# A change to a kernel

A Trainium2 kernel in Tile. Each change is traced through the code before it is run; then its result is given, and at the end why.

## The inputs

From the reference program:

~~~python
D_MODEL = 1024
BATCH = 1
SEQ = 2048
DEPTH = 1
HEAD_DIM = 64
N_HEADS_SB = 4
N_HEADS_GM = 4
N_HEADS_RW = 4
N_HEADS_FX = 4
W_SB = N_HEADS_SB * HEAD_DIM
W_GM = N_HEADS_GM * HEAD_DIM
W_RW = N_HEADS_RW * HEAD_DIM
W_FX = N_HEADS_FX * HEAD_DIM
D_MIX = W_SB + W_GM + W_RW + W_FX
BLOCK_Q = 128
CHUNK = 128
RW_DECAY_LORA = 64
RW_AAA_LORA = 64
RW_GATE_LORA = 128
SB_COLS = 3 * W_SB
GM_COLS = 2 * W_GM
RW_COLS = 3 * W_RW + RW_DECAY_LORA + RW_AAA_LORA + RW_GATE_LORA
FX_COLS = 3 * W_FX + N_HEADS_FX
D_IN_PROJ = SB_COLS + GM_COLS + RW_COLS + FX_COLS
N_EXPERT_GROUPS = 4
EXPERTS_PER_GROUP = 8
N_EXPERTS = N_EXPERT_GROUPS * EXPERTS_PER_GROUP
TOP_K = 2
EXPERT_HIDDEN = 512
MOE_BLOCK = 128
RMS_EPS = 1e-6
LN_EPS = 1e-5
GN_EPS = 64e-5
L2_EPS = 1e-12
kernel_name = 'hymba_style_sb_gmlp_rwkv7_fox_hiermoe'
~~~

The reference program's inputs, by name, type and shape:

~~~text
x: float32 [1, 2048, 1024]
norm1_g: float32 [1, 1024]
w_in: float32 [1, 1024, 3076]
gm_w_s: float32 [1, 4, 128, 128]
gm_b: float32 [1, 4, 128]
rw_mu: float32 [1, 1024]
rw_w0: float32 [1, 256]
rw_w2: float32 [1, 64, 256]
rw_a0: float32 [1, 256]
rw_a2: float32 [1, 64, 256]
rw_g2: float32 [1, 128, 256]
rw_k_k: float32 [1, 256]
rw_k_a: float32 [1, 256]
rw_r_k: float32 [1, 4, 64]
rw_gn_w: float32 [1, 256]
rw_gn_b: float32 [1, 256]
fx_b_f: float32 [1, 4]
w_out: float32 [1, 1024, 1024]
norm2_g: float32 [1, 1024]
router_group_w: float32 [1, 1024, 4]
router_group_b: float32 [1, 4]
router_expert_w: float32 [1, 1024, 32]
router_expert_b: float32 [1, 32]
exp_w_gate: float32 [1, 32, 1024, 512]
exp_w_up: float32 [1, 32, 1024, 512]
exp_w_down: float32 [1, 32, 512, 1024]
final_norm_g: float32 [1024]
~~~

## The kernel

This version passes the check below. Parts that the changes do not touch are left out, as marked.

~~~python
from contextlib import ExitStack
import concourse.bass as bass
import concourse.tile as tile
from concourse import mybir
from concourse._compat import with_exitstack
from concourse.ap import dram_disjoint_views
F32 = mybir.dt.float32
F32R = mybir.dt.float32r
BF = mybir.dt.bfloat16
I32 = mybir.dt.int32
AF = mybir.ActivationFunctionType
OP = mybir.AluOpType
AX = mybir.AxisListType
PSUM = bass.MemoryType.PSUM
T = 2048
D = 1024
KD = 8
# ... lines 18 to 20 left out
HD = 64
# ... lines 22 to 24 left out
    return bass.AP(tensor=ap.tensor, offset=ap.offset + offset, ap=pattern)
# ... lines 26 to 28 left out
        self.ident = pool.tile([128, 128], F32, name="ident")
        nc.gpsimd.memset(self.ident, 1.0)
        nc.gpsimd.affine_select(self.ident, self.ident, pattern=[[-1, 128]], compare_op=OP.is_equal,
                                fill=0.0, base=0, channel_multiplier=1)
# ... lines 33 to 46 left out
def rsqrt_small(nc, pool, v, shape, tag, y=None):
    i = pool.tile(shape, I32, name=f"ri{tag}")
    if y is None:
        y = pool.tile(shape, F32, name=f"ry{tag}")
    w = pool.tile(shape, F32, name=f"rw{tag}")
    nc.vector.tensor_scalar(i, v.bitcast(I32), 1, None, op0=OP.logical_shift_right)
    nc.vector.tensor_scalar(y.bitcast(I32), i, -1.0, float(0x5f3759df), op0=OP.mult, op1=OP.add)
    for _ in range(3):
        nc.vector.scalar_tensor_tensor(w, y, -0.5, v, op0=OP.mult, op1=OP.mult)
        nc.vector.tensor_mul(w, w, y)
        nc.vector.scalar_tensor_tensor(y, w, 1.5, y, op0=OP.add, op1=OP.mult)
    return y
# ... lines 59 to 66 left out
        xp = ctx.enter_context(tc.tile_pool(name="a_x", bufs=5))
        ep = ctx.enter_context(tc.tile_pool(name="a_e", bufs=4))
        hp = {j: ExitStack() for j in range(4)}
        hps = {j: hp[j].enter_context(tc.tile_pool(name=f"a_h{j}", bufs=1)) for j in range(3, -1, -1)}
        ps = ctx.enter_context(tc.tile_pool(name="a_ps", bufs=5, space=PSUM))
        gate = ExitStack()
# ... lines 73 to 76 left out
        ss = sp.tile([128, NT, 2], F32, name="ss")
        v = sp.tile([128, NT], F32, name="v")
        rs = sp.tile([128, NT], F32, name="rs")
        rb = sp.tile([128, T], F32, name="rb")
        lo, hi = [], []
        def raw():
            return xp.tile([128, 512], F32, name="raw", tag="raw")
# ... lines 84 to 89 left out
        def part(j, k0):
            for k in (k0, k0 + 1):
                xt = raw()
                nc.sync.dma_start(xt, xT[k * 128:(k + 1) * 128, j * 512:(j + 1) * 512])
                g = gcol[:, k:k + 1]
                nc.scalar.activation(hi[j][:, k], xt, AF.Copy, scale=g)
                nc.vector.scalar_tensor_tensor(lo[j][:, k], xt, g, hi[j][:, k].bitcast(F32), op0=OP.mult, op1=OP.subtract)
# ... lines 97 to 110 left out
        def weights(c0, n, steps=None):
# ... lines 112 to 228 left out
        nc.scalar.activation(a, a, AF.Exp, scale=-1.0)
        nc.scalar.activation(a, a, AF.Ln, bias=1.0)
# ... lines 231 to 251 left out
        s2 = ep.tile([128, 512], F32, name="e").rearrange("p (i g c) -> p i g c", i=2, c=HD)
# ... lines 253 to 272 left out
def attention(tc, K, ctx, sT, sV, cumD, mixT):
    nc = tc.nc
    cp = ctx.enter_context(tc.tile_pool(name="at_c", reuse_waits="tile", bufs=1))
    hp = ctx.enter_context(tc.tile_pool(name="at_h", reuse_waits="tile", bufs=5))
    rp = ctx.enter_context(tc.tile_pool(name="at_r", reuse_waits="tile", bufs=2))
    sp = ctx.enter_context(tc.tile_pool(name="at_s", reuse_waits="tile", bufs=12))
    tp = ctx.enter_context(tc.tile_pool(name="at_t", reuse_waits="tile", bufs=3))
    op = ctx.enter_context(tc.tile_pool(name="at_o", reuse_waits="tile", bufs=2))
    ps = ctx.enter_context(tc.tile_pool(name="at_ps", reuse_waits="tile", bufs=4, space=PSUM))
    po = ctx.enter_context(tc.tile_pool(name="at_po", reuse_waits="tile", bufs=1, space=PSUM))
    cq = cp.tile([128, NT, NH], F32, name="cq")
    with nc.allow_non_contiguous_dma(reason="small"):
        for h in range(NH):
            nc.sync.dma_start(cq[:, :, h], cumD[h].rearrange("(i p) -> p i", p=128))
    def bank():
        return ps.tile([128, 512], F32, name="bk", tag="bk")
    class Head:
        def __init__(self, h, sb):
# ... lines 291 to 294 left out
            if sb:
                self.vc = cp.tile([64, NT], F32, name="vc", bufs=2)
                with nc.allow_non_contiguous_dma(reason="small"):
                    nc.sync.dma_start(self.vc, dram(sV, 127 * 516 + self.v0, [[1, HD], [128 * 516, NT]]))
        def load(self, c):
            h, t0 = self.h, c * 512
            raw = rp.tile([128, 512], F32, name="raw", tag="raw")
            for s in range(2):
# ... lines 303 to 315 stand in the diff
            if self.sb:
                u = rp.tile([128, 4, HD], F32, name="u")
# ... lines 318 to 364 left out
            bias = tp.tile([128, 1], F32, name="bias")
# ... lines 366 to 374 left out
        def weigh(self, b, p, S, o, first, last):
# ... lines 376 to 384 left out
            for e in range(2):
                j = 2 * p + e
                x0, x1, o0 = (256, 384, 128) if top and e else (256 * e, 256 * e + 256, 0)
                nc.tensor.matmul(o[64 * e:64 * e + 64, o0:256], self.v[j // 4][:, j % 4], tq[:, x0:x1],
                                 start=first, stop=last, skip_group_check=True)
        def out(self, b, o, rq):
            ol = op.tile([64, 256], F32, name="ol")
            oo = op.tile([64, 256], F32, name="oo")
            if b:
                nc.scalar.activation(ol, o[64:128], AF.Copy)
            else:
                nc.vector.memset(ol[:, 0:128], 0.0)
                nc.scalar.activation(ol[:, 128:256], o[64:128, 128:256], AF.Copy)
            if self.sb:
                for a in range(2):
                    s = slice(a * 128, a * 128 + 128)
                    nc.vector.scalar_tensor_tensor(oo[:, s], o[0:64, s], self.vc[:, 2 * b + a:2 * b + a + 1], ol[:, s],
                                                   op0=OP.add, op1=OP.add)
            else:
                t = bank()
                for a in range(2):
                    nc.tensor.transpose(t[:, a * 128:a * 128 + 128], rq[:, a:a + 1].to_broadcast([128, 128]), K.ident)
                nc.vector.tensor_add(oo, o[0:64], ol)
                nc.vector.tensor_mul(oo, t[0:64, 0:256], oo)
            r0 = (0 if self.sb else 768) + self.h * HD
            nc.sync.dma_start(mixT[r0:r0 + HD, b * 256:b * 256 + 256], oo)
        def block(self, b):
            S = [{}, {}]
            rq = None if self.sb else tp.tile([128, 2], F32, name="rq")
            o = []
            def weigh(p, first, last):
                if first:
                    o.append(po.tile([128, 256], F32, name="o"))
# ... lines 418 to 445 left out
    for sb in (True, False):
# ... lines 447 to 461 left out
CK = 128
# ... lines 463 to 469 left out
        def fill(name, shape, dt=F32, v=0.0):
# ... lines 471 to 484 left out
        self.bones = fill("bones", [128, 128], F32, 1.0)
# ... lines 486 to 517 left out
        self.one = fill("one", [128, CK], F32, 1.0)
# ... lines 519 to 530 left out
def rwkv(tc, K, R, ctx, sT, prm, mixT):
    nc = tc.nc
    def pool(name, bufs, **kw):
        return ctx.enter_context(tc.tile_pool(name=name, bufs=bufs, side="right", reuse_waits="tile", **kw))
    cp = pool("rw_c", 1)
    mp = pool("rw_m", 2)
    pp = pool("rw_p", 1)
    xp = pool("rw_x", 1)
    qp = pool("rw_q", 2)
    ps = pool("rw_ps", 3, space=PSUM)
    Q = 512
    QC = Q // CK
    def bank(shape):
        return ps.tile(shape, F32, name="bk", tag="bk")
# ... lines 545 to 548 left out
    def scaled(name, src, s):
        t = cp.tile(list(src.shape), F32, name=name)
        nc.vector.tensor_scalar(t, src, s, None, op0=OP.mult)
        return t
    mu = load("mu", prm["mu"], [128, 8])
    om = cp.tile([128, 8], F32, name="om")
# ... lines 555 to 562 left out
        rkb.append(cp.tile([128, 128], F32, name=f"rkb{c}"))
# ... lines 564 to 569 left out
    gb = cp.tile([128, 2], F32, name="gb")
# ... lines 571 to 574 left out
    def ch(t):
        return t.rearrange("p (c t) -> p c t", t=CK)
    def mixed(dst, row, q):
        raw = xp.tile([128, Q + 1], F32, name="raw", bufs=2)
        r0 = 1024 + row * 128
        if q == 0:
            nc.vector.memset(raw[:, 0:1], 0.0)
            nc.sync.dma_start(raw[:, 1:], sT[r0:r0 + 128, 0:Q])
# ... lines 583 to 596 stand in the diff
        nc.vector.tensor_copy(e, y[:, :, :, None].to_broadcast([128, QC, 2, HD]))
        yield
# ... lines 599 to 602 left out
    def prep(q, c, lora, out):
        cs = slice(c * 128, c * 128 + 128)
        v1 = {n: t[:, c:c + 1] for n, t in vec.items()}
        ar = qp.tile([128, QC, 2, CK], F32, name="ar")
        bk = qp.tile([128, QC, 2, CK], F32, name="bkt")
# ... lines 608 to 610 left out
        sq = pp.tile([128, Q], F32, name="sq")
        nc.scalar.activation(sq, k, AF.Square, scale=v1["k_k"])
# ... lines 613 to 615 left out
        p1 = bank([128, Q])
        nc.tensor.matmul(p1, w2a2[0:64, cs], lora[0:64], start=True, stop=True)
        nc.scalar.activation(th, p1, AF.Tanh, bias=v1["w0"], scale=0.5)
        yield
        p2 = bank([128, Q])
        nc.tensor.matmul(p2, w2a2[64:128, cs], lora[64:128], start=True, stop=True)
        nc.scalar.activation(a, p2, AF.Tanh, bias=v1["a0"], scale=0.5)
# ... lines 623 to 633 left out
        nc.scalar.activation(em, mid, AF.Exp, scale=KAPPA / 2)
        nc.scalar.activation(ms, mid[:, 0:1], AF.Exp, scale=-KAPPA / 2)
        nc.scalar.activation(dd, dd, AF.Exp, scale=-KAPPA / 2)
        yield
        e1, e2 = th, ec
        nc.scalar.activation(e1, ec, AF.Exp, scale=-KAPPA / 2)
        nc.scalar.activation(e2, ec, AF.Exp, scale=KAPPA / 2)
# ... lines 641 to 646 left out
        nc.gpsimd.tensor_mul(k, t, k)
        nc.vector.scalar_tensor_tensor(a, a, 1.0, kk, op0=OP.add, op1=OP.mult)
        nc.vector.scalar_tensor_tensor(ar[:, :, 0, 1:CK], ch(kk)[:, :, 1:CK], -2.0, ch(e1)[:, :, 0:CK - 1],
                                       op0=OP.mult, op1=OP.mult)
        nc.vector.scalar_tensor_tensor(ar[:, :, 0, 0], ch(kk)[:, :, 0], -2.0, em, op0=OP.mult, op1=OP.mult)
        nc.vector.tensor_mul(ar[:, :, 1, :], ch(r), ch(e1))
        nc.vector.tensor_mul(bk[:, :, 0, :], ch(a), ch(e2))
        nc.vector.tensor_mul(bk[:, :, 1, :], ch(k), ch(e2))
        nc.gpsimd.tensor_mul(r, r, k)
        yield
        p3 = bank([128, Q])
        nc.tensor.matmul(p3, rkb[c], r, start=True, stop=True)
        bon = pp.tile([128, Q], F32, name="bon", bufs=2)
        nc.vector.tensor_mul(bon, p3, vT)
        out.extend([ar, bk, vT, bon, ms, dd])
    def group(q, c, g, ar, bk, vT, ms, dd, y, Ms):
        S = R.sets[g]
        for _ in range(2 * g):
            yield
        c0 = 2 * g
        tA = bank([128, 2, 2, 128])
        tB = bank([128, 2, 2, 128])
        for i in range(2):
            nc.tensor.transpose(tA[:, i, 0], ar[:, c0 + i, 0], K.ident)
            nc.tensor.transpose(tA[:, i, 1], bk[:, c0 + i, 0], K.ident)
# ... lines 672 to 682 left out
        for s in range(2):
            hs = slice(s * HD, s * HD + HD)
            p1 = bank([128, 2, 2, 128])
            p2 = bank([128, 2, 2, 128])
            for i in range(2):
                nc.tensor.matmul(p1[:, i], bk[hs, c0 + i, 0], ar[hs, c0 + i], start=True, stop=True)
            for i in range(2):
                nc.tensor.matmul(p2[:, i], bk[hs, c0 + i, 1], ar[hs, c0 + i], start=True, stop=True)
            nc.vector.copy_predicated(S["bd32"][:, s], bc(R.up32, 2), p1[:, :, 0])
            for h in range(2):
                nc.scalar.activation(S["od"][64 * h:64 * h + 32, s, :, h], p1[64 * h:64 * h + 32, :, 0, 64 * h + 32:64 * h + 64], AF.Copy)
            nc.scalar.activation(blk[:, s], p1[0:64, :, 0, 64:128], AF.Copy)
            nc.vector.copy_predicated(S["rbT"][:, s], bc(R.upd, 2), p1[:, :, 1])
# ... lines 696 to 703 left out
        for b in range(4):
            bs = slice(b * 32, b * 32 + 32)
# ... lines 706 to 708 left out
        nc.gpsimd.tensor_scalar(xc, bc(R.r32, 4), 1.0, 0.0, op0=OP.mult, op1=OP.add)
# ... lines 710 to 815 left out
        sq = pp.tile([128, Q], F32, name="sq")
# ... lines 817 to 842 left out
    def start(q, c, ms):
        if q:
            M = mp.tile([128, HD], F32, name=f"M{c}")
# ... lines 846 to 855 left out
    units = [(q, c) for q in range(4) for c in range(2)]
    sh, cur, last = [], [], None
    interleave(front(0, 0, sh, cur))
    yield
    gp = pool("rw_g", 2)
    R.buffers(tc, pool("rw_b", 1))
    yield
    for n, (q, c) in enumerate(units):
        ar, bk, vT, bon, ms, dd, sg = cur
        start(q, c, ms)
        y = pp.tile([128, Q], F32, name="y", bufs=2)
        nxt = []
        jobs = [group(q, c, g, ar, bk, vT, ms, dd, y, Ms) for g in range(QC // 2)]
        if last:
# ... lines 870 to 875 left out
        last, cur = (q, c, y, bon, sg), nxt
    interleave(post(*last))
NE = 32
NG = 4
NL = NE + NG
CAP = T
# ... lines 882 to 893 stand in the diff
    nc.gpsimd.memset(t, 0)
    nc.gpsimd.memset(t[:, :, 1], T)
# ... lines 896 to 898 left out
    src = t[:, None].to_broadcast([128, n, 64, 4])
# ... lines 900 to 903 left out
def out_weights(tc, ctx, rp, w_out):
    nc = tc.nc
    def pool(name, bufs, **kw):
        return ctx.enter_context(tc.tile_pool(name=name, bufs=bufs, side="right", reuse_waits="tile", **kw))
    cp = pool("c_c", 1)
# ... lines 909 to 915 left out
        r = rp.tile([128, D], F32, name="wr", tag="wr")
        nc.sync.dma_start(r, w_out[k * 128:(k + 1) * 128, :])
        nc.scalar.activation(wh[:, k], r, AF.Copy)
        eng = nc.gpsimd if k % 2 else nc.vector
        eng.tensor_sub(wl[:, k], r, wh[:, k].bitcast(F32))
    return cp, ep, mp, ps, wh, wl
def out_proj(tc, K, ahead, pre, mixT, x, g2b, wr, br, xacc, h2D, table, gtab, sel, meta, early):
    nc = tc.nc
    cp, ep, mp, ps, wh, wl = pre
    with ExitStack() as ctx:
        hp = ctx.enter_context(tc.tile_pool(name="c_h", reuse_waits="tile", bufs=2))
        sp = ctx.enter_context(tc.tile_pool(name="c_s", reuse_waits="tile", bufs=2))
        pt = ctx.enter_context(tc.tile_pool(name="c_pt", reuse_waits="tile", bufs=2, space=PSUM))
        pl = ctx.enter_context(tc.tile_pool(name="c_pl", reuse_waits="tile", bufs=1, space=PSUM))
        gb = cp.tile([128, D], F32, name="gb")
# ... lines 931 to 974 left out
            ss = sp.tile([128, 1], F32, name="ss")
# ... lines 976 to 1031 left out
            rp = pl.tile([128, 2, NL], F32, name="rp")
# ... lines 1033 to 1054 left out
def sort_slots(tc, K, cp, ps, hp, cnt, base, desc, table, out, meta, early):
    nc = tc.nc
    one = K.ident[0:NE, 0:NE]
# ... lines 1058 to 1086 left out
    sel = cp.tile([1, 4, NE], F32, name="self")
# ... lines 1088 to 1091 left out
    nc.vector.tensor_scalar(sel[:, 1], sel[:, 1], 0.0, None, op0=OP.max)
    nc.vector.scalar_tensor_tensor(sel[:, 2], sel[:, 0], float(CAP), c, op0=OP.mult, op1=OP.add)
    nc.vector.tensor_reduce(st[:, 0:1], sel[:, 1], AX.X, OP.max)
# ... lines 1095 to 1100 stand in the diff
    pc = ps.tile([NE, 1], F32, name="rp")
    early.marks.append(nc.tensor.matmul(pc, scr, v[:, 0:1], start=True, stop=True))
    nc.vector.tensor_scalar(pick, pc, float(CAP // MC), None, op0=OP.mult)
    recs = hp[0].tile([128, KD, 128], F32, name="hT")[0:NE].bitcast(I32).rearrange("p a b -> p (a b)").rearrange("p (c f) -> p c f", f=4)
    nc.gpsimd.indirect_dma_start(out=recs.rearrange("p c f -> p (c f)"), out_offset=None,
                                 in_=table[0:NE * CAP].rearrange("(e c) f -> e (c f)", c=MC),
                                 in_offset=bass.IndirectOffsetOnAxis(ap=pick, axis=0))
# ... lines 1108 to 1114 left out
        src = f[:, 1 + i, 128:192]
# ... lines 1116 to 1129 left out
        self.gate = pool.tile([128, NE], F32, name="l_gate", bufs=1)
# ... lines 1131 to 1145 left out
class Early:
    def __init__(self, tc, pool, table, h2D):
        self.nc, self.pool, self.table, self.h2D = tc.nc, pool, table, h2D
    def load(self, cnt):
# ... lines 1150 to 1152 left out
        self.first = pool.tile([1, 1], F32, name="c0", bufs=1)
        nc.vector.tensor_scalar(self.first, cnt[0:1, 0:1], 128.0, None, op0=OP.min)
        self.row = pool.tile([1, 1], I32, name="r0", bufs=1)
        nc.vector.tensor_copy(self.row, self.first)
        self.marks = []
        self.X = gather_rows(nc, pool, self.h2D[0:CUT * 128 + 128], self.m[:, 0:1])
    def turn(self, K, pt):
        nc = self.nc
        self.xt = self.pool.tile([128, KD, 128], F32, name="X", tag="X")
        for c in range(2):
            t = pt.tile([128, 4, 128], F32, name="t")
            for k in range(4):
                nc.tensor.transpose(t[:, k], self.X[:, (4 * c + k) * 128:(4 * c + k) * 128 + 128], K.ident)
            nc.scalar.activation(self.xt[:, 4 * c:4 * c + 4], t, AF.Copy)
# ... lines 1167 to 1213 stand in the diff
            for nm, r in raw.items():
                h = hp.tile(list(r.shape), F32R, name="wh", tag="wh")
                if after is not None:
# ... lines 1217 to 1221 left out
        class Meta:
            def __init__(self, s, m, acc):
                self.acc, self.m = acc, m
                self.tok, self.dst, self.gate = lists.tok[:, 0, s:s + 1], lists.tok[:, 1, s:s + 1], lists.gate[:, s:s + 1]
                if m:
                    self.otok = lists.otok[0:m, s:s + 1]
                    self.odst = lists.odst[m][:, s:s + 1]
                    self.ogate = lists.ogate[m][m:2 * m, s:s + 1]
            def gather(self):
                self.X = gather_rows(nc, early.pool, h2D, self.tok)
            def gather_over(self):
                self.X2 = xp.tile([64, D], F32, name="X2", bufs=1)[0:self.m]
                nc.gpsimd.indirect_dma_start(out=self.X2, out_offset=None, in_=h2D,
                                             in_offset=bass.IndirectOffsetOnAxis(ap=self.otok, axis=0))
        class Rows(Meta):
            def __init__(self, row, acc):
# ... lines 1238 to 1241 left out
                ds = xp.tile([64, 1], I32, name="do", bufs=1)
                nc.vector.tensor_scalar(ds, d[:, 1:2], 2.0, lists.half[32], op0=OP.mult, op1=OP.add)
                self.otok, self.odst, self.ogate = d[0:32, 0:1], ds, d.bitcast(F32)[32:64, 2:3]
                self.gather_over()
        class Main:
            def __init__(self, M):
# ... lines 1248 to 1255 stand in the diff
                        nc.tensor.transpose(t[:, k], X[:, (4 * c + k) * 128:(4 * c + k) * 128 + 128], K.ident)
                    split(nc, t, self.xh[:, 4 * c:4 * c + 4], self.xl[:, 4 * c:4 * c + 4])
                self.g = ps.tile([128, FH], F32, name="pg", bufs=1)
                self.u = ps.tile([128, FH], F32, name="pu", bufs=1)
            def up(self, w, c):
                for o in range(4):
                    k = 4 * c + o
                    for p, nm in ((self.g, "g"), (self.u, "u")):
                        h, l, _ = w[nm, k // 2]
                        nc.tensor.matmul(p, self.xh[:, k], h[:, k % 2], start=(k == 0), stop=False)
                        nc.tensor.matmul(p, self.xh[:, k], l[:, k % 2], start=False, stop=False)
                    for p, nm in ((self.g, "g"), (self.u, "u")):
# ... lines 1268 to 1275 stand in the diff
                for k in range(4):
                    nc.tensor.transpose(t[:, k], s[:, k * 128:k * 128 + 128], K.ident)
# ... lines 1278 to 1281 left out
            def down(self, w, c):
                for k in (2 * c, 2 * c + 1):
                    h, l, _ = w["d", k]
                    for i, (a, src) in enumerate(((self.hh, h), (self.hh, l), (self.hl, h))):
# ... lines 1286 to 1297 stand in the diff
                self.ds, self.gate = early.m[:, 1:2], early.m.bitcast(F32)[:, 2:3]
                self.xt, self.n = early.xt, 0
# ... lines 1300 to 1308 left out
                        self.n += 1
            def turn(self):
# ... lines 1311 to 1317 stand in the diff
                for k in (2 * c, 2 * c + 1):
                    for b in range(2):
                        nc.tensor.matmul(self.q[b], self.ht[:, k], w["d", k][2][:, 0, b * 512:b * 512 + 512],
                                         start=(k == 0), stop=(k == 3))
        class Over:
# ... lines 1323 to 1353 left out
                s = xp.tile([128, FH], F32, name="s2")
# ... lines 1355 to 1378 left out
            def done(self):
                n = 2 * self.m
                y = xp.tile([128, 512], F32, name="y2", bufs=1)[0:n]
                if self.m == 64:
                    nc.scalar.activation(y, self.q, AF.Copy)
# ... lines 1384 to 1429 stand in the diff
        def gather_over(u):
            if u < NE and units[u][1]:
                metas[u].gather_over()
        fin = []
        A = First()
# ... lines 1435 to 1437 left out
        A.act()
        A.turn()
# ... lines 1440 to 1445 stand in the diff
        M = Rows(row, xg[0])
        metas[1].gather()
        metas[2].gather()
        B = Over(M)
# ... lines 1450 to 1453 left out
        mains[1].up(ws[1], 0)
        B.turn()
# ... lines 1456 to 1461 stand in the diff
        gather_over(2)
        for u in range(1, NE):
# ... lines 1464 to 1466 left out
            A, w = mains.pop(u), ws.pop(u)
# ... lines 1468 to 1470 left out
                B.act()
            A.act()
# ... lines 1473 to 1478 stand in the diff
            gather_over(u + 2)
            if nxt:
                nxt.up(ws[u + 1], 0)
            for c in range(2):
                A.down(w, c)
# ... lines 1484 to 1501 stand in the diff
                n = nc.values_load(sel[0:1, 1, bass.ds(s, 1)], min_val=0, max_val=T)
                with tc.If(n > 0):
                    e = nc.values_load(sel[0:1, 0, bass.ds(s, 1)], engines=SP, min_val=0, max_val=NE - 1)
                    row = nc.values_load(sel[0:1, 2, bass.ds(s, 1)], engines=SP, min_val=0, max_val=NE * CAP - CAP + 192)
                    w = {nm: (None, None, r) for nm, r in weights.raw(e).items()}
                    with tc.For_i(0, n, 32) as b:
                        B = Over(Rows(row + b, xacc))
# ... lines 1509 to 1515 left out
                X = early.pool.tile([128, D], F32, name="X", tag="X")
# ... lines 1517 to 1520 left out
def model(ctx, tc, x, xT, g1, w_in, wsT, bT, mu, w0, w2, a0, a2, g2, k_k, k_a, r_k, gn_w, gn_b, bf, w_out, g2b,
          wr, br, w_gate, w_up, w_down, gfb, out):
    nc = tc.nc
    dp = ctx.enter_context(tc.tile_pool(name="dram", bufs=1, space=bass.MemoryType.DRAM))
    sT = dp.tile([T, T], F32, name="sT")
    sV = dp.tile([T, 516], F32, name="sV")
    mixT = dp.tile([D, T], F32, name="mixT")
# ... lines 1528 to 1532 left out
    cp = ctx.enter_context(tc.tile_pool(name="consts", bufs=1))
    K = Consts(tc, cp)
    prm = dict(mu=mu, w0=w0, w2=w2, a0=a0, a2=a2, g2=g2, k_k=k_k, k_a=k_a, r_k=r_k, gn_w=gn_w, gn_b=gn_b)
    right = ExitStack()
    with tc.tile_pool(name="r_consts", bufs=1) as rp:
        R = RwConsts(tc, K, rp)
# ... lines 1539 to 1547 left out
    rp = ctx.enter_context(tc.tile_pool(name="e_r", reuse_waits="tile", bufs=NR))
    pre = out_weights(tc, right, rp, w_out)
    sel = rp.tile([1, 4, NE], I32, name="sel", bufs=1)
    weights = Weights(tc, rp, w_gate, w_up, w_down)
# ... lines 1552 to 1558 stand in the diff
def layouts(i):
    import numpy as np
# ... lines 1561 to 1575 left out
def kernel(**inputs):
# ... lines 1577 to 1581 left out
    for n, a in enumerate(layouts({k: np.asarray(v) for k, v in inputs.items()})):
        arrays[f"in_{n}"] = a
        args.append(nc.dram_tensor(f"in_{n}", a.shape, mybir.dt.from_np(a.dtype), kind="ExternalInput").ap())
# ... lines 1585 to 1589 left out
~~~

## The check

Each version is built for the chip and then run in the instruction-level simulator with its race detector on. The run must end, and the outputs must be finite and agree with the reference within bounds. A version can fail by a data race, a semaphore race, a deadlock, NaN or inf, wrong values, a read of memory that it has not written, or a refusal by the build. The simulator fills memory that was never written with NaN and refuses most reads of bytes that still belong to an earlier tile. Tile gives a tile its slot at its first write; tiles of one tag take their slots in the order in which the code first writes them, while other ready work may be reordered; a deadlock over slots is found when the kernel is built. The race detector takes semaphore waits and drains, with what follows from them, as order. Queue order serves between TensorE's matmuls and transposes, except in the row-tile case below; on another engine it does not order a compute instruction's write after an earlier compute instruction's read, whatever the distance. It also counts as data races, when nothing orders them, two engines on one PSUM bank and 32-partition quadrant, reads included; two matmuls from different row tiles of one tiling mode into one bank and quadrant; and two Pool instructions in which different Q7 cores both read or both write the same 16 partitions, the cores being counted from each operand's start partition. A wait on an engine's compute instruction covers its earlier compute instructions. Most reads of SBUF or PSUM bytes last written under another tensor's name are refused, padding included.

## Change 1, to the kernel above

~~~diff
--- before.py
+++ after.py
@@ -303,13 +303,13 @@
                 nc.sync.dma_start(raw[s * 64:s * 64 + 64], sT[self.k0:self.k0 + HD, t0:t0 + 512])
             kh = hp.tile([128, 512], F32R, name="kh")
             kl = hp.tile([128, 512], F32R, name="kl")
-            nc.scalar.activation(kh, raw, AF.Copy)
+            (nc.scalar.activation(kh, raw, AF.Copy) if self.sb else nc.gpsimd.tensor_scalar(kh, raw, 1.0, 0.0, op0=OP.mult, op1=OP.add))
             nc.gpsimd.tensor_sub(kl, raw, kh.bitcast(F32))
             raw = rp.tile([128, 512], F32, name="raw", tag="raw")
             for s in range(2):
                 nc.sync.dma_start(raw[s * 64:s * 64 + 64], sT[self.q0:self.q0 + HD, t0:t0 + 512])
             qs = hp.tile([128, 512], F32R, name="qs", bufs=2)
-            nc.scalar.activation(qs, raw, AF.Copy)
+            (nc.scalar.activation(qs, raw, AF.Copy) if self.sb else nc.gpsimd.tensor_scalar(qs, raw, 1.0, 0.0, op0=OP.mult, op1=OP.add))
             nc.gpsimd.tensor_sub(qs[64:128], raw[64:128], qs[64:128].bitcast(F32))
             v = hp.tile([128, 4, HD], F32, name="v")
             nc.sync.dma_start(v, sV[t0:t0 + 512, self.v0:self.v0 + HD].rearrange("(i p) c -> p i c", p=128))
@@ -583,14 +583,17 @@
         else:
             nc.sync.dma_start(raw, sT[r0:r0 + 128, q * Q - 1:q * Q + Q])
         t = pp.tile([128, Q], F32, name="big", tag="big")
-        nc.scalar.activation(t, raw[:, 1:], AF.Copy, scale=om[:, row:row + 1])
-        nc.vector.scalar_tensor_tensor(dst, raw[:, 0:Q], mu[:, row:row + 1], t, op0=OP.mult, op1=OP.add)
+        if q < 2:
+            nc.scalar.activation(t, raw[:, 1:], AF.Copy, scale=om[:, row:row + 1])
+        else:
+            nc.gpsimd.tensor_scalar(t, raw[:, 1:], om[:, row:row + 1], 0.0, op0=OP.mult, op1=OP.add)
+        (nc.vector if q < 2 else nc.gpsimd).scalar_tensor_tensor(dst, raw[:, 0:Q], mu[:, row:row + 1], t, op0=OP.mult, op1=OP.add)
     def head_rsqrt(sq, op0, a, op1, b, tag):
-        p = bank([128, QC, 128])
+        p = bank([128, QC, 2])
         for j in range(QC):
-            nc.tensor.matmul(p[:, j], sq[:, j * CK:j * CK + CK], R.bones, start=True, stop=True)
+            nc.tensor.matmul(p[:, j], sq[:, j * CK:j * CK + CK], R.bones[:, 0:128:HD], start=True, stop=True)
         v = mp.tile([128, QC, 2], F32, name=f"hv{tag}")
-        nc.vector.tensor_scalar(v, p.rearrange("p j (h c) -> p j h c", h=2)[:, :, :, 0], a, b, op0=op0, op1=op1)
+        nc.vector.tensor_scalar(v, p, a, b, op0=op0, op1=op1)
         yield
         y = rsqrt_small(nc, mp, v, [128, QC, 2], tag)
         e = pp.tile([128, QC, 2, HD], F32, name="big", tag="big")
@@ -882,12 +885,15 @@
 ROWS = NE * CAP + 256
 GT = 5
 GR = (128, 128, 128, 128, 64)
+FINALS = {(9, 17, 24)[g] + i: ((g, i),) for g in range(3) for i in range(GT)}
 MC = 256
 NR = 18
 CUT = 12
 PINS = (4, 5, 10, 13)
 CAPS = ((160, 160, 192, 160, 160, 128, 128, 128),) + ((192, 160, 160, 160, 160, 128, 128, 128),) * 3
 ORDER = ((0, 1, 5, 2, 6, 3, 4, 7),) + ((5, 0, 1, 6, 2, 3, 4, 7),) * 3
+PATCHED = (2,)
+TURNS = (0,) * 8 + (1,) * 8 + (2,) * 7 + (3,) * 8 + (2,)
 def route_setup(tc, pool, table, gtab, xacc):
     nc = tc.nc
     t = pool.tile([128, 64, 4], I32, name="tinit")
@@ -1095,6 +1101,9 @@
     nc.vector.tensor_reduce(st[:, 1:2], n[0:1, NE:NL], AX.X, OP.max)
     nc.vector.tensor_scalar(st[:, 1:2], st[:, 1:2], -float(sum(GR)), None, op0=OP.add)
     nc.vector.tensor_max(st[:, 0:1], st[:, 0:1], st[:, 1:2])
+    for g in PATCHED:
+        nc.vector.tensor_copy(sel[:, 1, 8 * g + 7:8 * g + 8], p[:, 1, 8 * g + 7:8 * g + 8])
+        nc.vector.tensor_scalar(sel[:, 2, 8 * g + 7:8 * g + 8], sel[:, 0, 8 * g + 7:8 * g + 8], float(CAP), None, op0=OP.mult)
     nc.vector.tensor_scalar(sel[:, 3, 0:1], st[:, 0:1], 0.0, None, op0=OP.is_gt)
     nc.vector.tensor_copy(out, sel)
     pick = cp.tile([NE, 1], I32, name="pick")
@@ -1167,47 +1176,52 @@
 def behind(tc, a, b):
     tc.add_manual_dep(a.ins, b.ins.name, mybir.DependencyInfo(mybir.DependencyClass.NoSync, mybir.DependencyReason.DATA),
                       reason="order")
+def wait_for(tc, a, l):
+    for b in l:
+        tc.add_manual_dep(a.ins, b.ins.name, mybir.DependencyInfo(mybir.DependencyClass.Sync, mybir.DependencyReason.DATA),
+                          reason="rows in DRAM")
 def gather_rows(nc, pool, src, at):
     X = pool.tile([128, D], F32, name="X", tag="X")
     nc.gpsimd.indirect_dma_start(out=X, out_offset=None, in_=src, in_offset=bass.IndirectOffsetOnAxis(ap=at, axis=0))
     return X
 def rows(t, r, n):
     return t[r:r + n] if isinstance(r, int) else t[bass.ds(r, n)]
+PARTS = [(nm, c) for c in range(4) for nm in "gu"] + [("d", c) for c in range(4)]
 class Weights:
     def __init__(self, tc, pool, w_gate, w_up, w_down):
         self.nc, self.pool = tc.nc, pool
         self.src = {"g": w_gate, "u": w_up, "d": w_down}
-    def raw(self, e, after=None, c0=0, c1=4, down=True):
+    def raw(self, e, after=None, parts=PARTS, room=None):
         out = {}
-        for c in range(c0, c1):
-            for nm in "gu":
-                out[nm, c] = self.part(nm, e, c, 2, after)
-        for c in range(4 if down else 0):
-            out["d", c] = self.part("d", e, c, 1, after)
+        for nm, c in parts:
+            n = 1 if nm == "d" else 2
+            shape = [128, n, 1024 // n]
+            r = room[nm, c](shape) if room else self.pool.tile(shape, F32, name="wr", tag="wr")
+            if after is not None:
+                self.nc.gpsimd.tensor_copy(r[0:1, 0, 0:1], after)
+            v = rows(self.src[nm], e, 1).rearrange("o a b -> (o a) b")
+            self.nc.sync.dma_start(r, v[c * n * 128:(c + 1) * n * 128, :].rearrange("(k p) f -> p k f", p=128))
+            out[nm, c] = r
         return out
-    def part(self, nm, e, c, n, after):
-        r = self.pool.tile([128, n, 1024 // n], F32, name="wr", tag="wr")
-        if after is not None:
-            self.nc.gpsimd.tensor_copy(r[0:1, 0, 0:1], after)
-        v = rows(self.src[nm], e, 1).rearrange("o a b -> (o a) b")
-        self.nc.sync.dma_start(r, v[c * n * 128:(c + 1) * n * 128, :].rearrange("(k p) f -> p k f", p=128))
-        return r
 def experts(tc, K, rp, weights, first, h2D, table, gtab, sel, lists, early, xacc, gfb, out):
     nc = tc.nc
     FH = 512
     xg = dram_disjoint_views(xacc, NG)
-    outs = dram_disjoint_views(out, NG * GT)
+    outs = dram_disjoint_views(out, NG)
     SP = (mybir.EngineType.SP,)
     with ExitStack() as ctx:
+        hp = ctx.enter_context(tc.tile_pool(name="e_h", reuse_waits="tile", bufs=7))
         cp = ctx.enter_context(tc.tile_pool(name="e_c", reuse_waits="tile", bufs=1))
         fp = ctx.enter_context(tc.tile_pool(name="e_f", reuse_waits="tile", bufs=2))
-        hp = ctx.enter_context(tc.tile_pool(name="e_h", reuse_waits="tile", bufs=7))
         xp = ctx.enter_context(tc.tile_pool(name="e_x", reuse_waits="tile", bufs=2))
         pt = ctx.enter_context(tc.tile_pool(name="e_pt", reuse_waits="tile", bufs=2, space=PSUM))
         pv = ctx.enter_context(tc.tile_pool(name="e_pv", reuse_waits="tile", bufs=1, space=PSUM))
         ps = ctx.enter_context(tc.tile_pool(name="e_ps", reuse_waits="tile", bufs=2, space=PSUM))
         py = ctx.enter_context(tc.tile_pool(name="e_py", reuse_waits="tile", bufs=2, space=PSUM))
-        gb = cp.tile([128, D], F32, name="gfb")
+        def at(pool, tag):
+            return lambda shape: pool.tile(shape, F32, name=tag, tag=tag)
+        first[1].update(weights.raw(1, None, PARTS[6:], dict(zip(PARTS[6:], (
+            at(xp, "xh"), at(xp, "xl"), at(xp, "y"), at(fp, "fx"), at(fp, "fx"), at(cp, "gfb"))))))
         lst = cp.tile([128, NG, GT, 4], I32, name="lst")
         def cut(raw, after=None):
             out = {}
@@ -1248,8 +1262,8 @@
                 X = M.X
                 self.acc = M.acc
                 self.ds, self.gate = M.dst, M.gate
-                self.xh = xp.tile([128, KD, 128], F32R, name="xh")
-                self.xl = xp.tile([128, KD, 128], F32R, name="xl")
+                self.xh = xp.tile([128, KD, 128], F32R, name="xh", tag="xh")
+                self.xl = xp.tile([128, KD, 128], F32R, name="xl", tag="xl")
                 for c in range(2):
                     t = pt.tile([128, 4, 128], F32, name="t", tag="t")
                     for k in range(4):
@@ -1268,8 +1282,7 @@
                         nc.tensor.matmul(p, self.xl[:, k], w[nm, k // 2][0][:, k % 2], start=False, stop=(k == KD - 1))
             def act(self):
                 self.s = xp.tile([128, FH], F32, name="s", bufs=1)
-                nc.scalar.activation(self.s, self.g, AF.Silu)
-                nc.vector.tensor_mul(self.s, self.u, self.s)
+                self.marks = (nc.scalar.activation(self.s, self.g, AF.Silu), nc.vector.tensor_mul(self.s, self.u, self.s))
             def turn(self):
                 s = self.s
                 t = pt.tile([128, 4, 128], F32, name="t", tag="t")
@@ -1286,12 +1299,32 @@
                         for b in range(2):
                             nc.tensor.matmul(self.q[b], a[:, k], src[:, 0, b * 512:b * 512 + 512],
                                              start=(k == 0 and i == 0), stop=(k == 3 and i == 2))
+            def scaled(self, tag):
+                self.y = xp.tile([128, D], F32, name="y", tag=tag)
+                for b in range(2):
+                    nc.scalar.activation(self.y[:, b * 512:b * 512 + 512], self.q[b], AF.Copy, scale=self.gate)
+            def add(self):
+                self.put = nc.gpsimd.indirect_dma_start(out=self.acc, out_offset=bass.IndirectOffsetOnAxis(ap=self.ds, axis=0),
+                                             in_=self.y, in_offset=None, bounds_check=T - 1, oob_is_err=False, compute_op=OP.add)
             def done(self):
-                y = xp.tile([128, D], F32, name="y")
-                for b in range(2):
-                    nc.scalar.activation(y[:, b * 512:b * 512 + 512], self.q[b], AF.Copy, scale=self.gate)
-                nc.gpsimd.indirect_dma_start(out=self.acc, out_offset=bass.IndirectOffsetOnAxis(ap=self.ds, axis=0),
-                                             in_=y, in_offset=None, bounds_check=T - 1, oob_is_err=False, compute_op=OP.add)
+                self.scaled("y")
+                self.add()
+            def fetch(self, g):
+                self.x3 = xp.tile([128, D], F32, name="y", tag="y")
+                wait_for(tc, nc.gpsimd.indirect_dma_start(out=self.x3, out_offset=None, in_=self.acc,
+                                                          in_offset=bass.IndirectOffsetOnAxis(ap=self.ds, axis=0)), puts[g])
+            def patch(self, pin=None):
+                X = self.x3
+                for b in (1, 0):
+                    bs = slice(b * 512, b * 512 + 512)
+                    m = nc.vector.scalar_tensor_tensor(X[:, bs], self.q[b], self.gate, X[:, bs], op0=OP.mult, op1=OP.add)
+                    if pin is not None:
+                        behind(tc, m, pin)
+                norm(X, 128)
+            def put_rows(self, g):
+                X = self.x3
+                wait_for(tc, nc.gpsimd.indirect_dma_start(out=outs[g], out_offset=bass.IndirectOffsetOnAxis(ap=self.ds, axis=0),
+                                                          in_=X, in_offset=None, bounds_check=T - 1, oob_is_err=False), ends[g])
         class First(Main):
             def __init__(self):
                 self.acc = xg[0]
@@ -1311,7 +1344,7 @@
                 t = pt.tile([128, 4, 128], F32, name="t", tag="t")
                 for k in range(4):
                     nc.tensor.transpose(t[:, k], self.s[:, k * 128:k * 128 + 128], K.ident)
-                self.ht = xp.tile([128, 4, 128], F32, name="hf", bufs=1)
+                self.ht = xp.tile([128, FH], F32, name="s2").rearrange("p (k t) -> p k t", k=4)
                 nc.scalar.activation(self.ht, t, AF.Copy)
                 self.q = [py.tile([128, 512], F32, name="q") for _ in range(2)]
             def down(self, w, c):
@@ -1384,46 +1417,68 @@
                 else:
                     nc.scalar.activation(y, self.q[64:128], AF.Copy)
                     nc.vector.tensor_add(y, self.q[0:64], y)
-                nc.gpsimd.indirect_dma_start(out=self.acc, out_offset=bass.IndirectOffsetOnAxis(ap=self.ds, axis=0),
+                self.put = nc.gpsimd.indirect_dma_start(
+                                             out=self.acc, out_offset=bass.IndirectOffsetOnAxis(ap=self.ds, axis=0),
                                              in_=y, in_offset=None, bounds_check=2 * T - 1, oob_is_err=False, compute_op=OP.add)
-        def norm(x, n):
+        def norm(x, n, marks=()):
             x = x[0:n]
             j = fp.tile([128, D], BF, name="junk", bufs=1)
             ss = xp.tile([128, 1], F32, name="ss")[0:n]
-            nc.scalar.activation(j[0:n], x, AF.Square, accum_out=ss)
-            nc.vector.tensor_scalar(ss, ss, 1.0 / D, 1e-6, op0=OP.mult, op1=OP.add)
+            ops = (nc.scalar.activation(j[0:n], x, AF.Square, accum_out=ss),
+                   nc.vector.tensor_scalar(ss, ss, 1.0 / D, 1e-6, op0=OP.mult, op1=OP.add))
+            for a, b in zip(ops, marks):
+                behind(tc, a, b)
             rs = rsqrt_small(nc, xp, ss, [n, 1], f"f{n}")
             nc.vector.scalar_tensor_tensor(x, x, rs, gb[0:n], op0=OP.mult, op1=OP.mult)
         class Final:
             def __init__(self, g, i, X=None):
                 self.g, self.i, self.n = g, i, GR[i]
                 self.at = lst[0:self.n, g, i, 1:2]
-                self.X = fp.tile([128, D], F32, name="fx") if X is None else X
-                nc.gpsimd.indirect_dma_start(out=self.X[0:self.n], out_offset=None, in_=xg[g],
-                                             in_offset=bass.IndirectOffsetOnAxis(ap=self.at, axis=0))
-            def done(self):
-                norm(self.X, self.n)
-                nc.gpsimd.indirect_dma_start(out=outs[self.g * GT + self.i], out_offset=bass.IndirectOffsetOnAxis(ap=self.at, axis=0),
-                                             in_=self.X[0:self.n], in_offset=None, bounds_check=T - 1, oob_is_err=False)
-        def finish(g):
-            last = [Final(g, i, rp.tile([128, D], F32, name="wr", tag="wr")) for i in range(GT)]
-            for F in last:
-                F.done()
-        units = [(8 * g + r, CAPS[g][r] - 128) for g in range(NG) for r in ORDER[g]]
+                self.X = fp.tile([128, D], F32, name="fx", tag="fx") if X is None else X
+                wait_for(tc, nc.gpsimd.indirect_dma_start(out=self.X[0:self.n], out_offset=None, in_=xg[g],
+                                                          in_offset=bass.IndirectOffsetOnAxis(ap=self.at, axis=0)), puts[g])
+            def done(self, marks=()):
+                norm(self.X, self.n, marks)
+                self.write()
+            def write(self):
+                w = nc.gpsimd.indirect_dma_start(out=outs[self.g], out_offset=bass.IndirectOffsetOnAxis(ap=self.at, axis=0),
+                                                 in_=self.X[0:self.n], in_offset=None, bounds_check=T - 1, oob_is_err=False)
+                for b in ends[self.g]:
+                    tc.declare_no_dep(w.ins, b.ins, reason="tokens of one list differ")
+                ends[self.g].append(w)
+        def finish(l):
+            for n, part in enumerate((l[:3], l[3:])):
+                ss = xp.tile([128, 3], F32, name="ssl")
+                nc.vector.memset(ss, 1.0)
+                for i, F in enumerate(part):
+                    x, a = F.X[0:F.n], ss[0:F.n, i:i + 1]
+                    j = fp.tile([128, D], BF, name="junk", bufs=1)[0:F.n]
+                    nc.scalar.activation(j, x, AF.Square, accum_out=a)
+                nc.vector.tensor_scalar(ss, ss, 1.0 / D, 1e-6, op0=OP.mult, op1=OP.add)
+                rs = rsqrt_small(nc, xp, ss, [128, 3], f"fl{n}")
+                for i, F in enumerate(part):
+                    x = F.X[0:F.n]
+                    eng = nc.gpsimd if i == 1 and 1 else nc.vector
+                    r = eng.scalar_tensor_tensor(x, x, rs[0:F.n, i:i + 1], gb[0:F.n], op0=OP.mult, op1=OP.mult)
+                    if (n, i) == (0,0):
+                        pin = r
+                    F.write()
+            return pin
+        ranks = [iter(o) for o in ORDER]
+        units = [(8 * g + r, CAPS[g][r] - 128) for g in TURNS for r in [next(ranks[g])]]
         ws, mains, metas, eid = {}, {}, {}, {}
         def meta(u):
             if 0 < u < NE:
                 s, m = units[u]
                 eid[u] = nc.values_load(sel[0:1, 0, s:s + 1], engines=SP, min_val=0, max_val=NE - 1) if u > 1 else u
-                metas[u] = Meta(s, m, xg[u // 8])
+                metas[u] = Meta(s, m, xg[s // 8])
         def gather(u):
             if u < NE:
                 metas[u].gather()
         def start(u):
             if u < NE:
                 mains[u] = Main(metas[u])
-                raw = first[1] if u == 1 else {}
-                raw.update(weights.raw(eid[u], c0=len(raw) // 2))
+                raw = first[1] if u == 1 else weights.raw(eid[u])
                 ws[u] = cut(raw, lists.gate[0:1, 0:1] if u == 1 else None)
         def ready(u):
             return Over(metas[u]) if u < NE and units[u][1] else None
@@ -1440,6 +1495,8 @@
         for c in range(2):
             A.down(w, c)
         A.done()
+        puts = {g: [] for g in range(NG)}
+        ends = {g: [] for g in range(NG)}
         for u in range(1, 4):
             meta(u)
         row = nc.values_load(early.row, engines=SP, min_val=0, max_val=128)
@@ -1456,6 +1513,7 @@
         gather_over(1)
         B.down(w)
         B.done()
+        puts[0] = [B.put]
         B = ready(1)
         if B:
             B.up(ws[1], 0)
@@ -1473,6 +1531,8 @@
             if u + 1 < NE:
                 mains[u + 1].up(ws[u + 1], 0)
             A.turn()
+            if u == NE - 1:
+                pin = finish(last)
             if B:
                 B.turn()
             nxt = ready(u + 1)
@@ -1484,18 +1544,32 @@
             if B:
                 B.down(w)
                 B.done()
-            A.done()
+                wait_for(tc, B.put, puts[TURNS[u]])
+            if u < NE - 1:
+                A.done()
+                wait_for(tc, A.put, puts[TURNS[u]])
+                puts[TURNS[u]] = [A.put]
+                if B:
+                    tc.declare_no_dep(A.put.ins, B.put.ins, reason="rows of one expert differ")
+                    puts[TURNS[u]].append(B.put)
+            else:
+                A.patch(pin)
+                A.put_rows(TURNS[u])
+            if u == NE - 2:
+                mains[NE - 1].fetch(TURNS[NE - 1])
+                room = [fp.tile([128, D], F32, name="fx", tag="fx") for _ in range(2)]
+                room += [early.pool.tile([128, D], F32, name="X", tag="X") for _ in range(2)]
+                room.append(xp.tile([64, D], F32, name="X2", bufs=1))
+                last = [Final(NG - 1, i, t) for i, t in enumerate(room)]
             B = nxt
-            g, i = divmod(u - 9, 8)
-            if u == 2:
+            if u == 6:
+                gb = cp.tile([128, D], F32, name="gfb", tag="gfb")
                 nc.sync.dma_start(gb, gfb.to_broadcast([128, D]))
                 for q in range(NG):
                     nc.sync.dma_start(lst[:, q], dram(gtab, q * CAP * 4, [[4, 128], [512, GT], [1, 4]]))
-            if fin:
-                fin.pop().done()
-            if 0 <= i < GT and g >= 0:
-                fin.append(Final(g, i))
-        finish(NG - 1)
+            for F in fin:
+                F.done(A.marks)
+            fin = [Final(*f) for f in FINALS.get(u, ())]
         m = nc.values_load(sel[0:1, 3, 0:1], min_val=0, max_val=1)
         with tc.If(m > 0):
             with tc.For_i(0, NE, 1) as s:
@@ -1552,7 +1626,7 @@
     first = []
     meta = Lists(tc, rp)
     early = Early(tc, ctx.enter_context(tc.tile_pool(name="e_q", reuse_waits="tile", bufs=2)), table, h2D)
-    out_proj(tc, K, lambda x: first.extend((weights.raw(0, x), weights.raw(1, x, c1=3, down=False))), pre, mixT, x, g2b, wr, br,
+    out_proj(tc, K, lambda x: first.extend((weights.raw(0, x), weights.raw(1, x, PARTS[:6]))), pre, mixT, x, g2b, wr, br,
              xacc, h2D, table, gtab, sel, meta, early)
     right.close()
     experts(tc, K, rp, weights, first, h2D, table, gtab, sel, meta, early, xacc, gfb, out)
~~~

### Trace

1. The hunks in order:
- Attention `load`: for non-`sb` heads, `kh` and `qs` are rounded on Pool instead of ScalarE.
- `mixed`: for q of 2 and 3, both operations move to Pool.
- `head_rsqrt`: the bank shrinks to [128,4,2] and the moving operand becomes two columns of `R.bones`.
- Constants: `FINALS`, `PATCHED`, `TURNS`. `sort_slots` rewrites `sel` for slot 23.
- `Weights.raw`: takes `parts` and `room`. Six weight parts of expert 1 borrow tags xh, xl, y, fx, fx, gfb.
- `experts`: pools reordered, `outs` cut to four views, `fetch`, `patch`, `put_rows`, `puts`, `ends` and a new `finish` added, First's `ht` moved to tag s2.
- `model`: the call passes `PARTS[:6]`.

2. Attention. Pool writes `kh` on 128 partitions, then `tensor_sub(kl, raw, kh...)` reads it: same cores, and a true read after write. The sharper case is `qs`. The new `tensor_scalar(qs, raw, 1.0, 0.0, ...)` starts at partition 0, so core 4 reads and writes partitions 64-79. The next Pool line, `tensor_sub(qs[64:128], raw[64:128], qs[64:128]...)`, starts at 64, so core 0 handles the same partitions. Both write `qs` and both read `raw`: do two cores race? The Trainium skill says consecutive Pool instructions are no barrier between Q7 cores, and that a wait on the producer's semaphore is needed. The second line reads `qs`, which the first wrote, so Tile records a read-after-write and makes it wait for the first to complete. That wait orders the write pair and the read pair alike. Operands are in SBUF, and Pool already wrote the F32R `qs` half before the change.

3. The reuse of a `qs` slot two loads later writes 128 partitions from Pool. The slot's release depends on all accessors, the `tensor_sub` included. That order is a wait too.

4. `mixed`, q=2: `raw[:, 1:]` times `om[:, row:row+1]` goes to `t`, then `scalar_tensor_tensor` on Pool reads `raw`, `mu`, `t`. As far as the printed lines show, everything is SBUF and starts at partition 0, with [128,1] scalars. The read of `t` carries a dependency. For q=0 and 1 the lines are unchanged. The Trainium skill does not list this opcode for Pool either way; the printed code has Pool `tensor_scalar`, `tensor_mul` and `tensor_sub`, so a small doubt about a refusal remains.

5. `head_rsqrt`. Before, 128 output columns per j were formed and columns 0 and 64 read (h=0,1, c=0). `R.bones[:, 0:128:HD]` picks exactly columns 0 and 64. Four matmuls write columns 0-1, 2-3, 4-5, 6-7 of one bank. Each clears has_written bits only, and none accumulates, so data stays. The vector reads [128,4,2], all written. Same values.

6. `TURNS` has 8+8+7+8+1 = 32 entries. Units 0-7 are group 0, 8-15 group 1, 16-22 group 2, 23-30 group 3, and 31 group 2 again. `ORDER[2]` ends with 7, so unit 31 is slot 23 with `CAPS` 128, m=0, hence no Over. `PATCHED` rewrites slot 8*2+7 = 23: the same slot. It comes after `st` is formed, so the overflow trigger is unaffected. In the fallback the whole list of that expert, from `sel[:,0]*CAP`, is added, which is right because the main path never adds it to `xacc`. The definition of `p` is left out; its first-plane meaning is not guessed at.

7. Weights. `PARTS` is g0,u0,...,g3,u3,d0..d3. `PARTS[:6]` ends at u2, and 12+6 = 18 = `NR`. `PARTS[6:]` is g3,u3,d0,d1,d2,d3, zipped with six rooms, each 4096 bytes per partition as the host tags are. The DMA fills each whole tile under its own name. Can the slots deadlock? g3 takes xh slot one, Main(1) slot two, and Main(2) waits until one of the two is released. `wh` has 7 buffers, and g3 is the seventh h of unit 1, so it needs none freed. u3, in xl, is the eighth: it waits for g0, freed by `mains[1].up(ws[1], 0)`, which needs only Main(1). d0 holds one y slot, First's `y` the other, and unit 1's `y` comes after d0 is cut for unit 1's `down`. d1 and d2 leave fx before unit 9. d3 leaves gfb before u=6. No cycle appears; the exact line of `start(2)` is left out.

8. First's `ht` under s2 has shape [128,512], as Over's `s2`, with two buffers: First and the first Over hold one each. The removed hf returns 2 KiB, while ssl and the new rsqrt tiles cost a few hundred bytes.

9. Accumulates into `xg`. At u=0 First's put precedes B's; no declaration removes that dependency, and `puts[0] = [B.put]` follows. Middle trip u=3 with an Over: B.put and A.put each wait on the previous list, the A/B edge is dropped, and the list becomes [A.put, B.put]. The Trainium skill warns that an accumulate beside another access of the same bytes loses data. Do A and B share rows? They are disjoint parts of one expert's list, and padding at T becomes at least 2T for B, past `2 * T - 1`, so it is dropped. Unit 4 waits on both members. Closed by `puts[TURNS[u]].append(B.put)`.

10. Finals. Keys are 9-13, 17-21, 24-28, after the last ordinary put of groups 0, 1, 2 (7, 15, 22). Each Final waits on `puts[g]`, and each completes one trip later with `A.marks`, set by `A.act()` in that trip on matching engines. `gb` is written at u=6, before the first norm at u=10. `lst` is likewise loaded at 6, used at 9. Writes to `outs[g]` drop mutual edges: tokens of one group list differ and padding T exceeds `T - 1`.

11. u=30: `A.done()` for group 3 precedes `Final(NG - 1, i, t)`, so `puts[3]` holds unit 30's put. The room is two fx (free since Final(2,4) finished at u=29), two X (all gathers consumed by `Main`) and X2 at 64 rows for `GR[4]` = 64. `fetch` takes a y slot; the one it replaces is unit 29's, which its put frees. It waits on `puts[2]`, unit 22's A and B. Unit 31 takes no further y. Padding index T reads `xg` row T; Final's gather uses column 1 of its list the same way, and the size of `xacc` is left out.

12. u=31: `finish(last)` memsets ss to 1.0, so column three of the second part is defined. Accumulators overwrite single columns. Only i=1 goes to Pool, starting at partition 0; `pin` comes from i=0 on Vector. `patch` has one PSUM input, `self.q[b]`, with X in SBUF and an SBUF gate: legal. `behind(tc, m, pin)` points to an earlier instruction, so no cycle. `put_rows` waits on `ends[2]`, five writes from u=25-29, so the patched rows overwrite the older ones.

13. Values: a patched token has all its other contributions of group 2 in `xacc` by unit 22, so `q*gate + x3` then norm equals the former sum up to rounding.

14. Weighing. No step yields a certain fault. The riskiest new access is the Pool `tensor_sub` on `qs[64:128]` after a Pool write from partition 0. It is closed by its own read `qs[64:128].bitcast(F32)`, which forces a wait. Next come the unseen `p`, the Pool opcode and the borrowed slots. The forecast is that the version will pass.

Verdict before the run: it passes the check (chance of passing: 77 in 100).

### Result

The version was refused by the build.

~~~text
ValueError: I-6527: Engine Pool is invalid for TensorScalarPtr instruction. Must be DVE. A scalar_tensor_tensor runs only on the Vector engine (DVE), and the compiler refuses the program. Use nc.vector.scalar_tensor_tensor
  line 876, in rwkv: interleave(*jobs)
  line 856, in interleave: next(g)
  line 837, in front: mixed(lora, 6, q)
  line 590, in mixed: (nc.vector if q < 2 else nc.gpsimd).scalar_tensor_tensor(dst, raw[:, 0:Q], mu[:, row:row + 1], t, op0=OP.mult, op1=OP.add)
~~~

## Trying a fix

The build refuses a `scalar_tensor_tensor` on Pool: I-6527 says that this instruction, there called TensorScalarPtr, must be on DVE. The traceback goes through `interleave` and `front` to `mixed(lora, 6, q)`. For q of 2 or 3 the change's expression `(nc.vector if q < 2 else nc.gpsimd)` picks Pool. The line just before it, the Pool `tensor_scalar` with `om[:, row:row + 1]`, was issued without complaint, so it can stay. Step 4 left this open as a small doubt about a refusal; step 12 accepted the same slip in `finish`, where `eng = nc.gpsimd if i == 1 and 1 else nc.vector` puts the second Final of each part on Pool. That line would be refused next. A repair has to issue both three-operand operations on Vector. Splitting them into two Pool operations would also do, but adds an instruction and, in `mixed`, another intermediate result.

~~~diff
--- before.py
+++ after.py
@@ -588,5 +588,5 @@
         else:
             nc.gpsimd.tensor_scalar(t, raw[:, 1:], om[:, row:row + 1], 0.0, op0=OP.mult, op1=OP.add)
-        (nc.vector if q < 2 else nc.gpsimd).scalar_tensor_tensor(dst, raw[:, 0:Q], mu[:, row:row + 1], t, op0=OP.mult, op1=OP.add)
+        nc.vector.scalar_tensor_tensor(dst, raw[:, 0:Q], mu[:, row:row + 1], t, op0=OP.mult, op1=OP.add)
     def head_rsqrt(sq, op0, a, op1, b, tag):
         p = bank([128, QC, 2])
@@ -1459,6 +1459,5 @@
                 for i, F in enumerate(part):
                     x = F.X[0:F.n]
-                    eng = nc.gpsimd if i == 1 and 1 else nc.vector
-                    r = eng.scalar_tensor_tensor(x, x, rs[0:F.n, i:i + 1], gb[0:F.n], op0=OP.mult, op1=OP.mult)
+                    r = nc.vector.scalar_tensor_tensor(x, x, rs[0:F.n, i:i + 1], gb[0:F.n], op0=OP.mult, op1=OP.mult)
                     if (n, i) == (0,0):
                         pin = r
~~~

Both `scalar_tensor_tensor` calls now name Vector, as the kernel did before the change, and the other printed Pool operations are of kinds it already used. Tile makes Vector wait for the Pool write of `t`; no tile or operand is added. The build stopped early, so what lies behind is untried: the borrowed weight slots, the space total, the dropped dependencies and the unseen `p`. These carry the remaining risk, and a pass is the likelier outcome. Chance of passing: 72 in 100.

The patched version passed the check.

The run confirms that both operations build on Vector and that nothing hidden behind the refusal fails the check; the patched version was not run on a chip. It does not prove the `finish` edit separately, since that line was never refused in a run. The patch cures the fault and adds no extra order. It gives up Pool's share of these two operations; the Pool `tensor_scalar` in `mixed` stays. No other printed place needs mending.

## Why change 1 failed

The rule comes from the build's message: `scalar_tensor_tensor` runs only on the Vector engine. Before the change `mixed` named `nc.vector` for every q, and the final scaling went through `norm`, which names `nc.vector` too; that kept both operations legal. The refusal does not depend on memory, start partitions or semaphores, so none of the order that the trace establishes could protect the line.

On a chip. The build refuses this version, so no program exists and nothing reaches a chip.

The trace in hindsight. Step 4 reached the fatal line and let it go: "a small doubt about a refusal remains". It checked memory, start partitions and scalars, and listed Pool's `tensor_scalar`, `tensor_mul` and `tensor_sub` beside an instruction that is none of them. Step 12 met the second instance, "Only i=1 goes to Pool, starting at partition 0", and asked nothing about the opcode; step 14 ranked the doubt below a hazard already closed.

The printed code gave a warning, though no proof: each `scalar_tensor_tensor` printed in the passing kernel is on `nc.vector`. The Trainium skill's Vector engine page names the instruction among Vector ones, which is a hint and not a ban on Pool.

The patched version keeps the `qs` Pool pair of step 2 and passes, which agrees with that step's closing. It also keeps the borrowed slots of step 7 and the rewritten `sel` of step 6, and the check found no fault in either.

To carry over. When a change moves an instruction to another engine, check that this exact opcode is allowed there, in each place it is moved and on each branch of a conditional engine choice; `scalar_tensor_tensor` is Vector only.
